# Row order of the MoE down-projection weights in SBUF, and the matching unit order of the transposed activations

A Trainium2 kernel in raw Bass, reviewed for correctness before it was run.

## The reference

~~~python
import math
import jax, jax.numpy as jnp
from jax import lax
import numpy as np
D_MODEL = 1024
BATCH = 1
SEQ = 256
DEPTH = 2
HEAD_DIM = 64
ROPE_THETA = 10000.0
EPS = 1e-6
SWA_WIDTH = D_MODEL // 2
SWA_Q_HEADS = SWA_WIDTH // HEAD_DIM
SWA_KV_HEADS = SWA_Q_HEADS // 4
SWA_GROUP = SWA_Q_HEADS // SWA_KV_HEADS
WINDOW = 128
BLOCK = 128
DIFF_V_DIM = 2 * HEAD_DIM
DIFF_WIDTH = D_MODEL - SWA_WIDTH
DIFF_HEADS = DIFF_WIDTH // DIFF_V_DIM
MIX_WIDTH = SWA_WIDTH + DIFF_WIDTH
COL_QA = SWA_Q_HEADS * HEAD_DIM
COL_KA = SWA_KV_HEADS * HEAD_DIM
COL_VA = SWA_KV_HEADS * HEAD_DIM
COL_QD = DIFF_HEADS * 2 * HEAD_DIM
COL_KD = DIFF_HEADS * 2 * HEAD_DIM
COL_VD = DIFF_HEADS * DIFF_V_DIM
IN_COLS = COL_QA + COL_KA + COL_VA + COL_QD + COL_KD + COL_VD
SPLITS = [COL_QA, COL_QA + COL_KA, COL_QA + COL_KA + COL_VA,
          COL_QA + COL_KA + COL_VA + COL_QD,
          COL_QA + COL_KA + COL_VA + COL_QD + COL_KD]
D_FF = 3584
N_EXPERTS = 8
TOP_K = 2
MOE_ROWS = 256
N_DENSE = (DEPTH + 1) // 2
N_MOE = DEPTH // 2
N_MOD = 6
kernel_name = "hybrid_swa_sink_diffattn_moe_adaln_encoder"
def rms_norm(x, g):
    xf = x.astype(jnp.float32)
    y = xf * lax.rsqrt(jnp.mean(xf * xf, axis=-1, keepdims=True) + EPS)
    return (y * g.astype(jnp.float32)).astype(x.dtype)
def rope_tables(positions):
    inv = 1.0 / (ROPE_THETA ** (jnp.arange(0, HEAD_DIM, 2, dtype=jnp.float32) / HEAD_DIM))
    ang = positions.astype(jnp.float32)[..., None] * inv
    return jnp.cos(ang)[:, :, None, :], jnp.sin(ang)[:, :, None, :]
def apply_rope(t, cos, sin):
    t1, t2 = jnp.split(t.astype(jnp.float32), 2, axis=-1)
    return jnp.concatenate([t1 * cos - t2 * sin, t2 * cos + t1 * sin], axis=-1).astype(t.dtype)
def window_attention(q, k, v, sink):
    B, S = q.shape[0], q.shape[1]
    nb = S // BLOCK
    qb = q.reshape(B, nb, BLOCK, SWA_KV_HEADS, SWA_GROUP, HEAD_DIM)
    def band(t):
        tb = t.reshape(B, nb, BLOCK, SWA_KV_HEADS, HEAD_DIM)
        tp = jnp.pad(tb, ((0, 0), (1, 1), (0, 0), (0, 0), (0, 0)))
        return jnp.concatenate([tp[:, :-2], tp[:, 1:-1], tp[:, 2:]], axis=2)
    kb, vb = band(k), band(v)
    q_pos = jnp.arange(S).reshape(nb, BLOCK)
    k_pos = (jnp.arange(nb)[:, None] - 1) * BLOCK + jnp.arange(3 * BLOCK)[None, :]
    kp = k_pos[:, None, :]
    valid = (jnp.abs(q_pos[:, :, None] - kp) <= WINDOW) & (kp >= 0) & (kp < S)
    s = jnp.einsum('bnqhgd,bnkhd->bnhgqk', qb, kb,
                   preferred_element_type=jnp.float32) * (HEAD_DIM ** -0.5)
    s = jnp.where(valid[None, :, None, None], s, -jnp.inf)
    sk = sink.astype(jnp.float32).reshape(1, 1, SWA_KV_HEADS, SWA_GROUP, 1, 1)
    m = jnp.maximum(s.max(axis=-1, keepdims=True), sk)
    p = jnp.exp(s - m)
    p = p / (p.sum(axis=-1, keepdims=True) + jnp.exp(sk - m))
    o = jnp.einsum('bnhgqk,bnkhd->bnqhgd', p.astype(v.dtype), vb)
    return o.reshape(B, S, SWA_WIDTH)
def diff_attention(q, k, v, lam, subln_g, lambda_init):
    B, S = q.shape[0], q.shape[1]
    nb = S // BLOCK
    qb = jnp.moveaxis(q.reshape(B, nb, BLOCK, DIFF_HEADS, 2, HEAD_DIM), 1, 0)
    def one_block(q_blk):
        s = jnp.einsum('bqhcd,bkhcd->bhcqk', q_blk, k,
                       preferred_element_type=jnp.float32) * (HEAD_DIM ** -0.5)
        p = jax.nn.softmax(s, axis=-1)
        a = p[:, :, 0] - lam * p[:, :, 1]
        return jnp.einsum('bhqk,bkhe->bqhe', a.astype(v.dtype), v)
    o = lax.map(one_block, qb)
    o = jnp.moveaxis(o, 0, 1).reshape(B, S, DIFF_HEADS, DIFF_V_DIM)
    o = rms_norm(o, subln_g) * (1.0 - lambda_init)
    return o.reshape(B, S, DIFF_WIDTH)
def token_mixer(h, cos, sin, w_in, w_out, sink, lq1, lk1, lq2, lk2, subln_g, lambda_init):
    B, S = h.shape[0], h.shape[1]
    proj = h @ w_in
    qa, ka, va, qd, kd, vd = jnp.split(proj, SPLITS, axis=-1)
    qa = apply_rope(qa.reshape(B, S, SWA_Q_HEADS, HEAD_DIM), cos, sin)
    ka = apply_rope(ka.reshape(B, S, SWA_KV_HEADS, HEAD_DIM), cos, sin)
    va = va.reshape(B, S, SWA_KV_HEADS, HEAD_DIM)
    qd = apply_rope(qd.reshape(B, S, 2 * DIFF_HEADS, HEAD_DIM), cos, sin).reshape(B, S, DIFF_HEADS, 2, HEAD_DIM)
    kd = apply_rope(kd.reshape(B, S, 2 * DIFF_HEADS, HEAD_DIM), cos, sin).reshape(B, S, DIFF_HEADS, 2, HEAD_DIM)
    vd = vd.reshape(B, S, DIFF_HEADS, DIFF_V_DIM)
    lam = (jnp.exp(jnp.sum(lq1.astype(jnp.float32) * lk1.astype(jnp.float32)))
           - jnp.exp(jnp.sum(lq2.astype(jnp.float32) * lk2.astype(jnp.float32))) + lambda_init)
    ya = window_attention(qa, ka, va, sink)
    yd = diff_attention(qd, kd, vd, lam, subln_g, lambda_init)
    return jnp.concatenate([ya, yd], axis=-1) @ w_out
def swiglu(h, w_gate, w_up, w_down):
    return (jax.nn.silu(h @ w_gate) * (h @ w_up)) @ w_down
def moe_swiglu(h, router_w, w_gate, w_up, w_down):
    B, S, D = h.shape
    xt = h.reshape(-1, D)
    N = xt.shape[0]
    logits = jnp.dot(xt, router_w, preferred_element_type=jnp.float32)
    top_val, top_idx = lax.top_k(logits, TOP_K)
    top_w = jax.nn.softmax(top_val, axis=-1)
    flat_e = top_idx.reshape(-1)
    flat_tok = jnp.repeat(jnp.arange(N, dtype=jnp.int32), TOP_K)
    flat_w = top_w.reshape(-1)
    order = jnp.argsort(flat_e)
    sorted_e = flat_e[order]
    counts = jnp.bincount(flat_e, length=N_EXPERTS)
    starts = jnp.cumsum(counts) - counts
    padded = (counts + MOE_ROWS - 1) // MOE_ROWS * MOE_ROWS
    pad_ends = jnp.cumsum(padded)
    pad_starts = pad_ends - padded
    dest = pad_starts[sorted_e] + jnp.arange(N * TOP_K) - starts[sorted_e]
    P = (N * TOP_K + MOE_ROWS - 1) // MOE_ROWS * MOE_ROWS + N_EXPERTS * MOE_ROWS
    n_chunks = P // MOE_ROWS
    buf_tok = jnp.full((P,), N, jnp.int32).at[dest].set(flat_tok[order])
    buf_w = jnp.zeros((P,), jnp.float32).at[dest].set(flat_w[order])
    chunk_e = jnp.minimum(jnp.searchsorted(pad_ends, jnp.arange(n_chunks) * MOE_ROWS, side='right'),
                          N_EXPERTS - 1)
    xs = xt[jnp.minimum(buf_tok, N - 1)].reshape(n_chunks, MOE_ROWS, D)
    def expert_block(args):
        xc, e = args
        return swiglu(xc, w_gate[e], w_up[e], w_down[e])
    ys = lax.map(expert_block, (xs, chunk_e)).reshape(P, D)
    out = jnp.zeros((N, D), ys.dtype).at[buf_tok].add(ys * buf_w[:, None].astype(ys.dtype), mode='drop')
    return out.reshape(B, S, D)
def setup_inputs(seed: int = 0) -> dict:
    key = jax.random.key(seed)
    ks = jax.random.split(key, 24)
    f32 = jnp.float32
    nrm = lambda k, shape, s: jax.random.normal(k, shape, f32) * s
    D, F, E = D_MODEL, D_FF, N_EXPERTS
    return {
        "x": nrm(ks[0], (BATCH, SEQ, D), 1.0),
        "c": nrm(ks[1], (BATCH, D), 1.0),
        "positions": jnp.broadcast_to(jnp.arange(SEQ, dtype=jnp.int32)[None, :], (BATCH, SEQ)),
        "ada_w": nrm(ks[2], (DEPTH, D, N_MOD * D), D ** -0.5),
        "ada_b": nrm(ks[3], (DEPTH, N_MOD * D), 0.02),
        "norm_mix_g": 1.0 + nrm(ks[4], (DEPTH, D), 0.02),
        "norm_ffn_g": 1.0 + nrm(ks[5], (DEPTH, D), 0.02),
        "w_in": nrm(ks[6], (DEPTH, D, IN_COLS), D ** -0.5),
        "w_out": nrm(ks[7], (DEPTH, MIX_WIDTH, D), MIX_WIDTH ** -0.5),
        "sink": nrm(ks[8], (DEPTH, SWA_Q_HEADS), 0.5),
        "lam_q1": nrm(ks[9], (DEPTH, HEAD_DIM), 0.1),
        "lam_k1": nrm(ks[10], (DEPTH, HEAD_DIM), 0.1),
        "lam_q2": nrm(ks[11], (DEPTH, HEAD_DIM), 0.1),
        "lam_k2": nrm(ks[12], (DEPTH, HEAD_DIM), 0.1),
        "subln_g": 1.0 + nrm(ks[13], (DEPTH, DIFF_V_DIM), 0.02),
        "ffn_w_gate": nrm(ks[14], (N_DENSE, D, F), D ** -0.5),
        "ffn_w_up": nrm(ks[15], (N_DENSE, D, F), D ** -0.5),
        "ffn_w_down": nrm(ks[16], (N_DENSE, F, D), F ** -0.5),
        "router_w": nrm(ks[17], (N_MOE, D, E), D ** -0.5),
        "moe_w_gate": nrm(ks[18], (N_MOE, E, D, F), D ** -0.5),
        "moe_w_up": nrm(ks[19], (N_MOE, E, D, F), D ** -0.5),
        "moe_w_down": nrm(ks[20], (N_MOE, E, F, D), F ** -0.5),
        "final_g": 1.0 + nrm(ks[21], (D,), 0.02),
    }
def reference(x, c, positions, ada_w, ada_b, norm_mix_g, norm_ffn_g, w_in, w_out, sink,
              lam_q1, lam_k1, lam_q2, lam_k2, subln_g, ffn_w_gate, ffn_w_up, ffn_w_down,
              router_w, moe_w_gate, moe_w_up, moe_w_down, final_g):
    cos, sin = rope_tables(positions)
    c_act = jax.nn.silu(c)
    for layer in range(DEPTH):
        mod = c_act @ ada_w[layer] + ada_b[layer]
        sh_m, sc_m, g_m, sh_f, sc_f, g_f = [t[:, None, :] for t in jnp.split(mod, N_MOD, axis=-1)]
        lambda_init = 0.8 - 0.6 * math.exp(-0.3 * layer)
        h = rms_norm(x, norm_mix_g[layer]) * (1.0 + sc_m) + sh_m
        x = x + g_m * token_mixer(h, cos, sin, w_in[layer], w_out[layer], sink[layer],
                                  lam_q1[layer], lam_k1[layer], lam_q2[layer], lam_k2[layer],
                                  subln_g[layer], lambda_init)
        h = rms_norm(x, norm_ffn_g[layer]) * (1.0 + sc_f) + sh_f
        if layer % 2 == 0:
            i = layer // 2
            y = swiglu(h, ffn_w_gate[i], ffn_w_up[i], ffn_w_down[i])
        else:
            i = layer // 2
            y = moe_swiglu(h, router_w[i], moe_w_gate[i], moe_w_up[i], moe_w_down[i])
        x = x + g_f * y
    return rms_norm(x, final_g)
_drawn_inputs = setup_inputs
def setup_inputs(seed=0):
    import zlib
    import numpy as np
    out = dict(_drawn_inputs(seed))
    spreads = {}
    factors = {'norm_mix_g': 2.72,
     'sink': 64.0,
     'lam_q1': 4.274,
     'lam_q2': 2.974,
     'subln_g': 3.343,
     'final_g': 7.581}
    for name, (base, spread) in spreads.items():
        noise = np.random.default_rng([zlib.crc32(name.encode()), seed]).standard_normal(out[name].shape)
        drawn = base * np.exp(spread * noise) if base else spread * noise
        out[name] = __import__('jax').numpy.asarray(drawn.astype(out[name].dtype))
    for name, factor in factors.items():
        out[name] = (out[name] * factor).astype(out[name].dtype)
    return out
~~~

## The kernel before

This version passed the check below.

Parts that the change does not touch are left out, as marked.

~~~python
import collections
import math
from contextlib import ExitStack
import numpy as np
import concourse.bass as bass
from concourse import mybir
ALU = mybir.AluOpType
ACT = mybir.ActivationFunctionType
AX_X = mybir.AxisListType.X
F32 = mybir.dt.float32
F32R = mybir.dt.float32r
I32 = mybir.dt.int32
U32 = mybir.dt.uint32
P = 128
D = 1024
SEQ = 256
DEPTH = 2
NT = SEQ // P
KD = D // P
HEAD = 64
HALF = HEAD // 2
EPS = 1e-6
N_WIN = 8
N_DIFF = 4
WIN_WIDTH = 512
IN_COLS = 2304
D_FF = 3584
BLOCK = 512
NB = D_FF // BLOCK
HB = BLOCK // 2
N_EXP = 8
MAX_OVER = 5
SCALE = HEAD ** -0.5
MASKED = -1e30
ROUNDER = 12582912.0
TWO_PI_PARTS = (6.28125, 0.0019350051879882812, 3.0199159819567e-07)
CH = 4096
PART = CH // 2
PARTS = 6
IN_CHUNKS = 5
OUT_CHUNKS = 2
ADA_CHUNKS = 12
RING = 3
SPARE = (RING, RING + 1)
ADA_FIRST = 4
ADA_LATER = [[(layer, n) for n in range(ADA_FIRST, ADA_CHUNKS)] for layer in range(DEPTH)]
ADA_STEP = [0, 1, 2, 3, 4, 5, 6, 7]
ADA_DENSE = [(1, n) for n in range(ADA_FIRST)]
ADA_DENSE_SLOT = [0, 1, 2, 1]
IN_PARTS, OUT_PARTS = 2 * IN_CHUNKS, 2 * OUT_CHUNKS
IN_BASE = [0, IN_PARTS + OUT_PARTS + NB * PARTS]
OUT_BASE = [b + IN_PARTS for b in IN_BASE]
FF_BASE = [b + OUT_PARTS for b in OUT_BASE]
UNITS = 16
PAIRS = UNITS // 2
IN_ORDER = [(0, 0), (1, 0), (0, 1), (1, 1)] + [(c, t) for c in range(2, IN_CHUNKS) for t in range(NT)]
IN_BANK = [0, 1, 2, 3, 4, 5, 6, 7, 0, 1]
OUT_ORDER = [(0, 0), (1, 0), (0, 1), (1, 1)]
OUT_BANK = {(0, 0): 2, (1, 0): 4, (0, 1): 3, (1, 1): 5}
VECS = 7 * KD
LEAD = [(s, a) for s in range(2) for a in (1, 0)]
LEAD_BANK = [(0, 1), (4, 6)]
LEAD_UNITS = [0, 2, 1, 3]
LOGIT_BANK = (4, 6)
TURNS = 2 * NT
TURN_BANK = [[4, 5, 6, 7], [4, 5, 6, 7], [0, 1, 2, 3]]
NPH = 4
WIDE = (1024, 1024, 1024, 512)
HU = 256
GU_CHUNKS = (4, 4, 4, 2)
DOWN_CHUNKS = (2, 2, 2, 1)
RAWS = 9
EARLY = 2
FIRST_USE = (5, 0, 1, 3, 2, 4, 6, 7, 8)
SLOT_RANK = (0, 1, 6, 3, 7, 2, 5, 4)
SLOT_PASSES = ("A", "ABX", "X", "AX", "X", "AB", "X", "A")
GROUPS = ((0,), (1, 2), (3, 4), (5, 6), (7,))
OVER_PASSES = "AB"
PASS_ROWS = {"A": 64, "B": 64, "X": 32}
SLOT_CAP = [sum(PASS_ROWS[c] for c in passes) for passes in SLOT_PASSES]
SLOT_BASE = [sum(SLOT_CAP[:s]) for s in range(N_EXP)]
OVER_BASE = sum(SLOT_CAP)
OVER_CAP = 128
LAST = N_EXP - 1
GROUP_OF = [j for j, group in enumerate(GROUPS) for s in group]
GROUP_CAP = [sum(SLOT_CAP[s] for s in group) for group in GROUPS]
GROUP_BASE = [SLOT_BASE[group[0]] for group in GROUPS]
MOST = max(GROUP_CAP)
GROUP_AT = [0, max(GROUP_CAP[0::2])]
ROWS_WIDE = GROUP_AT[1] + max(GROUP_CAP[1::2])
UNIT_BANKS = {"A": (0, 1), "B": (2, 3), "X": (4,)}
TURN_AT = {"A": 1, "B": 3, "X": 4}
DOWN_AT = ({"A": (5, 0)}, {"A": (5, 0), "B": (6, 0), "X": (7, 0)}, {"X": (7, HU)}, {"A": (5, 0), "X": (7, 0)},
           {"X": (7, HU)}, {"A": (5, 0), "B": (6, 0)}, {"X": (7, 0)}, {"A": (5, 0)})
SHARES_BANK = (2, 4)
DOWN_FREE = (0, 1, 0, 3, 0, 4, 5, 6)
OVER_DOWN_AT = {"A": (5, 0), "B": (6, 0)}
GATHER_BANKS = ((2, 3, 6, 7), (0, 1, 2, 3), (0, 1, 2, 3), (0,))
FIRST_GATHER = (2, 3, 6, 7)
OVER_GATHER = (2, 3)
STEPS = [(s, n) for group in GROUPS for n in range(NPH) for s in group]
# ... lines 102 to 124 left out
CHUNK_PLAN = plan_chunks()
N_CHUNKS = len(CHUNK_PLAN)
OVER_ORDER = ([("gu", 0, i) for i in range(4)] + [("gu", 1, i) for i in range(4)] + [("down", 0, i) for i in range(2)]
              + [("gu", 2, i) for i in range(4)] + [("down", 1, i) for i in range(2)]
              + [("gu", 3, i) for i in range(2)] + [("down", 2, i) for i in range(2)] + [("down", 3, 0)])
OVER_CHUNKS = len(OVER_ORDER)
OVER_RING = 8
ADD_AT = {(2, 0): 0, (3, 0): 1, (4, 0): 2, (5, 0): 3, (6, 0): 4}
ADD_SLOTS = ((0,), (1,), (2,), (3,), (4,), (5, 6), (LAST,))
ADD_BANKS = ((0, 1, 2, 3), (2, 3, 5, 6), (0, 1, 2, 3), (4, 5, 6, 4), (0, 1, 2, 3), (2, 3, 4, 6))
ADD_QUARTERS = ((0, 2), (1, 3))
TOGETHER = len(ADD_BANKS) - 1
ROW_IDS = [(s, c) for s in range(N_EXP) for c in SLOT_PASSES[s]]
LAST_BANK = (2, 3, 6, 7)
TAIL = [("down", LAST, NPH - 2, 0), ("down", LAST, NPH - 2, 1), ("down", LAST, NPH - 1, 0)]
TAIL_PARTS = (2, 2, 4)
TAIL_FIRST = (0, 2, 4)
ROPE_GROUPS = [[(0, 8, 0)], [(0, 2, 4), (256, 4, 6)], [(0, 8, 8)], [(0, 4, 12)], []]
V_GROUPS = [[], [(128, 128, 0)], [], [(256, 256, 128)], [(0, 256, 384)]]
QK_TILES = 14
# ... lines 145 to 161 left out
class OverSlot:
# ... lines 163 to 169 left out
    def loaded(self, *chunk):
        p = OVER_ORDER.index(chunk)
        per = len(range(p % OVER_RING, OVER_CHUNKS, OVER_RING))
        return self.s * (32 * per) + 32 * (p // OVER_RING + 1)
    def used(self, *chunk):
        return self.s * OVER_CHUNKS + (OVER_ORDER.index(chunk) + 1)
# ... lines 176 to 215 left out
def build(nc, x_in, c_in, positions, inv_freq, ada_w, ada_b, mix_g, ffn_g, w_in, w_out, sink,
          lam_q1, lam_k1, lam_q2, lam_k2, subln_g, w_gate, w_up, w_down,
          router_w, moe_gate, moe_up, moe_down, final_g, out):
    plan = plan_ring()
    with ExitStack() as ctx:
# ... lines 221 to 230 left out
        W = place("weights", [P, RING, CH], F32, at_raw)
# ... lines 232 to 250 left out
        m_sgX = place("m_sgX", [P, HU], F32, at + 2048)
        m_actX = place("m_actX", [P, HU], F32, at + 3072)
        maTX = place("m_actTX", [P, 2, P], F32, at + 4096)
        ysbX = place("ysbX", [P, HU], F32, at + 5120)
# ... lines 255 to 261 left out
        E = place("E", [P, 2, 4, SEQ], F32, at + 5120)
        tmp = place("tmp", [P, 2, 512], F32, at + 9216)
        tmp_row = place("tmp_row", [P, 2, 512], F32, at + 13312)
        PT = place("PT", [P, 2, 4, P], F32, at + 13312)
# ... lines 266 to 277 left out
        m_sg = place("m_sg", [P, 4, HU], F32, at)
        m_act = place("m_act", [P, 4, HU], F32, at + 4 * HU * 4)
        maT = place("m_actT", [P, 2, 4, P], F32, at + 8 * HU * 4)
        at_pick = at + 12 * HU * 4
# ... lines 282 to 315 left out
        A = place("A", [P, DEPTH, 2, KD], F32)
# ... lines 317 to 388 left out
        ps = ctx.enter_context(nc.psum_tensor("ps", [P, 8, 512], F32))
        def sem(name):
            return ctx.enter_context(nc.semaphore(name))
# ... lines 392 to 414 left out
        logit_copied, logit_rows = sem("logit_copied"), sem("logit_rows")
        ffn_sq, xt_ps, xt_done = sem("ffn_sq"), sem("xt_ps"), sem("xt_done")
        first_gathered, first_rows = sem("first_gathered"), sem("first_rows")
        gap_ready, gap_exp, chosen_ready, pos_ps = (
            sem("gap_ready"), sem("gap_exp"), sem("chosen_ready"), sem("pos_ps"))
        dve_step, out_ready, out_written = sem("dve_step"), sem("out_ready"), sem("out_written")
        m_loaded = [sem(f"m_loaded{i}") for i in range(RAWS)]
        y_last, half_sq = sem("y_last"), sem("half_sq")
        def signals(name, loaded):
            return Signals(loaded, *(sem(name + what) for what in Signals._fields[1:]))
        over_less, over_picked = sem("over_less"), sem("over_picked")
        main = signals("m_", m_loaded)
        over = signals("o_", [sem(f"o_loaded{i}") for i in range(OVER_RING)])
        tail_loaded = [sem(f"tail_loaded{i}") for i in range(sum(TAIL_PARTS))]
        spread_ready, spread_ps, spread_done = sem("spread_ready"), sem("spread_ps"), sem("spread_done")
        pick_ready, summed, added, last_ps = sem("pick_ready"), sem("summed"), sem("added"), sem("last_ps")
        over_pick, over_summed, over_added = sem("over_pick"), sem("over_summed"), sem("over_added")
        over_marked = sem("over_marked")
        def bias_loads(layer, rounds):
            src = ada_b[layer].rearrange("(r g n) -> g r n", r=3, g=4)
            return [(modrow[32 * g:32 * g + 32, rounds, :], src[g][rounds].partition_broadcast(32))
                    for g in range(4)]
        row_loads = [
            (vecrows[0:KD, :], c_in[0].rearrange("(k p) -> k p", p=P)),
            (vecrows[KD:3 * KD, :], mix_g.rearrange("l (k p) -> (l k) p", p=P)),
            (vecrows[3 * KD:5 * KD, :], ffn_g.rearrange("l (k p) -> (l k) p", p=P)),
            (vecrows[5 * KD:VECS, :], ada_b[0, 0:2 * D].rearrange("(k p) -> k p", p=P)),
        ]
        step_loads = [
            (pos_i[:], positions[0].rearrange("(t p) -> p t", p=P)),
            (inv[:], inv_freq[0].partition_broadcast(P)),
        ]
        const_loads = [
            (sinks[:], sink.rearrange("l h -> (l h)").partition_broadcast(P)),
            (subg[:], subln_g.rearrange("l n -> (l n)").partition_broadcast(P)),
        ] + [(lamv[:, i, :], lam.rearrange("l n -> (l n)").partition_broadcast(P))
             for i, lam in enumerate((lam_q1, lam_k1, lam_q2, lam_k2))]
        CONSTS = 16 * len(const_loads)
        SETUP = 10
        ada_v = ada_w.rearrange("l (q k p) (r n) -> l r q p k n", k=2, p=P, r=3)
        ada_first = ada_w[0].rearrange("(k p) n -> p k n", p=P)
        in_v = w_in.rearrange("l (k p) n -> l p k n", p=P)
        out_v = w_out.rearrange("l (k p) n -> l p k n", p=P)
        def ff_views(g, u, d):
            return (g.rearrange("e (k p) (j n) -> e j p k n", p=P, n=BLOCK),
                    u.rearrange("e (k p) (j n) -> e j p k n", p=P, n=BLOCK),
                    d.rearrange("e (j k p) n -> e j p k n", p=P, k=BLOCK // P))
        dense_v = ff_views(w_gate, w_up, w_down)
        moe_gate_v = moe_gate[0].rearrange("e (k p) n -> e p k n", p=P)
        moe_up_v = moe_up[0].rearrange("e (k p) n -> e p k n", p=P)
        moe_down_v = moe_down[0].rearrange("e (t j p) n -> e t p j n", p=P, j=4)
        def gu_view(t, n):
            return t[:].rearrange("p (k g n) -> p k g n", g=2, n=WIDE[n])
        pair_banks = ps.rearrange("p (a b) n -> p a b n", b=2)
        def wide_passes(passes):
            return sum(c != "X" for c in passes)
        def first_row(k):
            at = (k % 2) * GROUP_CAP[0]
            return ps[:, FIRST_GATHER[k // 2], at:at + GROUP_CAP[0]]
        def gathered_at(n, banks, k):
            per = 512 // n
            return ps[:, banks[k // per], (k % per) * n:(k % per) * n + n]
        hg_ff = [t[:].rearrange("p c (k g n) -> p c k g n", k=4, g=2) for t in (Hg, Lg)]
        def turn_bank(i, one_bank):
            return ps[:, 6, (i % 2) * 2 * P:(i % 2) * 2 * P + 2 * P] if one_bank else ps[:, 6 + i % 2, 0:2 * P]
        def turned_rows(n, i):
            return ps[:, TURN_BANK[n % 3][i], :].rearrange("p (k n) -> p k n", k=4)
        def token_part(a, i):
            t, q = i // 2, i % 2
            return a[:, 4 * q:4 * q + 4, t * P:t * P + P]
        def tmp_part(i):
            return tmp[:, i % 2, :].rearrange("p (k n) -> p k n", k=4)
        def copied(n, i):
            return TURNS * (2 * (n // 3) + (1 if n % 3 else 0)) + i + 1
        def score_rows(par):
            return ps[:, 4 + 2 * par:6 + 2 * par, :].rearrange("p h (e n) -> p (h e) n", e=2)
        hd_ff = [t[:].rearrange("p (k n) -> p k n", n=D) for t in (Hd, Ld)]
        def held(slot):
            return W[:, slot, :] if slot < RING else spare[slot][:]
        def halves(hslot):
            return (Hg[:, hslot, :], Lg[:, hslot, :]) if hslot < 2 else (Hd[:], Ld[:])
        def straight_parts(kind, layer, c):
            base = IN_BASE[layer] + 2 * c + (IN_PARTS if kind == "out" else 0)
            n = PART if kind == "out" or c < IN_CHUNKS - 1 else PART // 2
            i = c + (IN_CHUNKS if kind == "out" else 0)
            hslot = 2 if (kind, c) == ("out", 1) else i % 2
            for h in range(2):
                if hslot == 2:
                    freed = 0
                elif i >= 2:
                    freed = base + h - 3
                elif layer:
                    freed = FF_BASE[0] + PARTS * (NB - 1) + 2 * i + h + 1
                else:
                    freed = 0
                yield base + h, plan[(kind, layer, c)][0], hslot, h * n, n, freed
        block = ctx.enter_context(nc.Block())
        def lead_block(n):
            s, a = LEAD[n]
            return (ps[:, LEAD_BANK[s][0], a * P:a * P + P], modrow[:, 0, (2 * a + s) * P:(2 * a + s) * P + P],
                    ps[:, LEAD_BANK[s][1], a * P:a * P + P])
        COLUMN_ROUNDS = [(), ((0, 1, 6), (0, 2, 7)), ((1, 0, 7),), ((1, 1, 6), (1, 2, 7))]
        NEW_KINDS = [[], [(0, (2, 6))], [(1, (0, 2))], [(1, (2, 6))]]
        @block.sync
        def _(sp):
            def free(holder):
# ... lines 521 to 527 left out
                else:
                    sp.wait_ge(hi_done, value)
                    sp.wait_ge(lo_done, value)
            def load(name, dst, src):
                slot, holder, _ = plan[name]
                free(holder)
                sp.dma_start(dst, src).then_inc(w_loaded[slot], 16)
            def ada(chunks):
                for layer, n in chunks:
# ... lines 537 to 550 left out
                     ada_first[:, :, at:at + 512])
            def columns_in(layer):
                for c in range(IN_CHUNKS) if layer else range(2, IN_CHUNKS):
                    n = 512 if c < IN_CHUNKS - 1 else 256
                    slot = plan[("in", layer, c)][0]
                    load(("in", layer, c), W[:, slot, 0:KD * n].rearrange("p (k n) -> p k n", k=KD),
                         in_v[layer, :, :, 512 * c:512 * c + n])
            def columns_out(layer, c):
                slot = plan[("out", layer, c)][0]
                load(("out", layer, c), W[:, slot, :].rearrange("p (k n) -> p k n", k=KD),
                     out_v[layer, :, :, 512 * c:512 * c + 512])
            def mixer(layer):
                columns_in(layer)
                columns_out(layer, 0)
                ada(ADA_LATER[layer])
                if layer:
                    early_chunks()
                columns_out(layer, 1)
            def dense():
                gate_v, up_v, down_v = dense_v
                with sp.Fori(0, NB) as j:
                    for c in range(2):
                        value = j * PARTS + (FF_BASE[0] - PARTS + 2 * c + 2)
                        sp.wait_ge(hi_done, value)
                        sp.wait_ge(lo_done, value)
                        dst = W[:, c, :].rearrange("p (k g n) -> p k g n", k=4, g=2)
                        for g, view in enumerate((gate_v, up_v)):
                            src = view[0, bass.ds(j, 1), :, 4 * c:4 * c + 4, :]
                            sp.dma_start(dst[:, :, g, :], src.rearrange("b p k n -> p (b k) n")).then_inc(
                                w_loaded[c], 16)
                    value = j * PARTS + FF_BASE[0]
                    sp.wait_ge(hi_done, value)
                    sp.wait_ge(lo_done, value)
                    src = down_v[0, bass.ds(j, 1), :, :, :]
                    sp.dma_start(W[:, 2, :].rearrange("p (k n) -> p k n", n=D),
                                 src.rearrange("b p k n -> p (b k) n")).then_inc(w_loaded[2], 16)
            def load_chunk(z, sig, e, kind, n, i):
                b = z.buffer(kind, n, i)
                if kind == "gu":
                    per = CH // (2 * WIDE[n])
                    dst = gu_view(raw[b], n)
                    for g, view in enumerate((moe_gate_v, moe_up_v)):
                        src = view[bass.ds(e, 1), :, per * i:per * i + per, 1024 * n:1024 * n + WIDE[n]]
                        sp.dma_start(dst[:, :, g, :], src.rearrange("a p k n -> p (a k) n")).then_inc(
                            sig.loaded[b], 16)
                elif sig is main and (kind, z.s, n, i) in TAIL:
                    at = TAIL.index((kind, z.s, n, i))
                    per = 4 // TAIL_PARTS[at]
                    dst = raw[b][:].rearrange("p (j n) -> p j n", n=D)
                    for h in range(TAIL_PARTS[at]):
                        src = moe_down_v[bass.ds(e, 1), 2 * n + i, :, per * h:per * h + per, :]
                        sp.dma_start(dst[:, per * h:per * h + per, :], src.rearrange("a p j n -> p (a j) n")).then_inc(
                            tail_loaded[TAIL_FIRST[at] + h], 16)
                else:
                    dst = raw[b][:].rearrange("p (j n) -> p j n", n=D)
                    for h in range(2):
                        src = moe_down_v[bass.ds(e, 1), 2 * n + i, :, 2 * h:2 * h + 2, :]
                        sp.dma_start(dst[:, 2 * h:2 * h + 2, :], src.rearrange("a p j n -> p (a j) n")).then_inc(
                            sig.loaded[b], 16)
            def first_free(r):
                if r in (5, 0, 1, 3):
                    sp.wait_ge(ada_used, ADA_CHUNKS + ADA_FIRST + {5: 4, 0: 5, 1: 6, 3: 8}[r])
                elif r == 2:
                    sp.wait_ge(hi_done, OUT_BASE[1] + 4)
                    sp.wait_ge(lo_done, OUT_BASE[1] + 4)
                elif r in (4, 6):
                    sp.wait_ge(parts_used, OUT_BASE[1] + 2)
                else:
                    sp.wait_ge(parts_used, OUT_BASE[1] + 4)
            def overflow():
                any_over = sp.value_load(table[0:1, 1, 0:1], min_val=0, max_val=1)
                with sp.If(any_over > 0):
                    with sp.Fori(0, MAX_OVER) as o:
                        used = sp.value_load(table[0:1, 1, bass.ds(o, 1)], min_val=0, max_val=1)
                        with sp.If(used > 0):
                            e = sp.value_load(table[0:1, 0, bass.ds(o + N_EXP, 1)], min_val=0, max_val=N_EXP - 1)
                            z = OverSlot(o)
                            for p, (kind, n, i) in enumerate(OVER_ORDER):
                                if p < OVER_RING:
                                    sp.wait_ge(main.used, CHUNK_PLAN[("gu", LAST, 0, 0)][0])
                                else:
                                    sp.wait_ge(over.used, z.used(*OVER_ORDER[p - OVER_RING]))
                                load_chunk(z, over, e, kind, n, i)
                            sp.wait_ge(over.used, z.used(*OVER_ORDER[-1]))
                            sp.dma_start(over_mark[0:1, :], inv_freq[0:1, 0:1]).then_inc(over_marked, 16)
            def early_chunks():
                for kind, s, n, i in chunk_order()[:EARLY]:
                    first_free(CHUNK_PLAN[(kind, s, n, i)][1])
                    load_chunk(MainSlot(s), main, N_EXP - 1, kind, n, i)
            def experts():
                expert = {0: N_EXP - 1}
                for kind, s, n, i in chunk_order()[EARLY:]:
                    if (kind, s, n, i) == ("gu", LAST, 0, 0):
                        overflow()
                    if s not in expert:
                        sp.wait_ge(table_ready, 1)
                        r = SLOT_RANK[s]
                        expert[s] = sp.value_load(table[0:1, 0, r:r + 1], min_val=0, max_val=N_EXP - 1)
                    g, b, _, prior = CHUNK_PLAN[(kind, s, n, i)]
                    if prior is None:
                        first_free(b)
                    else:
                        sp.wait_ge(main.used, prior + 1)
                    load_chunk(MainSlot(s), main, expert[s], kind, n, i)
            for dst, src in row_loads:
                sp.dma_start(dst, src).then_inc(rows_loaded, 16)
            lead_ada(0)
            lead_ada(1)
# ... lines 659 to 676 left out
        def _(pool):
# ... lines 678 to 712 left out
            for layer in range(DEPTH):
                norm(2 * layer)
                if layer == 0:
                    pool.wait_ge(cols_ready, 1)
                    for dst, src in const_loads:
                        pool.dma_start(dst, src).then_inc(consts_loaded, 16)
                spread_gate(layer, 0)
                for t in range(NT):
# ... lines 721 to 728 left out
        def _(act):
            for t in range(NT):
                act.dma_start(x[:, t, :], x_in[0, t * P:t * P + P, :]).then_inc(x_loaded, 16)
            for dst, src in step_loads:
                act.dma_start(dst, src, allow_slow_non_contiguous=True).then_inc(steps_loaded, 16)
            act.wait_ge(rows_loaded, 16 * len(row_loads))
            act.activation(vecrows[0:KD, :], vecrows[0:KD, :], ACT.Silu).then_inc(vec_silu, 1)
# ... lines 736 to 822 left out
            def high_part(base, loads, b, i):
                per = 32 if i < 4 else 16
                high(None, i // 2, i // 2, (i % 2) * PART, PART,
                     b * per + (loads[i // 2] + per), b * PARTS + (base + i - 5))
            def dense():
                base, nu = FF_BASE[0], 4
# ... lines 829 to 916 left out
            def overflow():
                any_over = act.value_load(table[0:1, 1, 0:1], min_val=0, max_val=1)
                with act.If(any_over > 0):
                    with act.Fori(0, MAX_OVER) as o:
                        used = act.value_load(table[0:1, 1, bass.ds(o, 1)], min_val=0, max_val=1)
                        with act.If(used > 0):
                            z = OverSlot(o)
# ... lines 924 to 955 left out
            for c in range(2, IN_CHUNKS):
                straight("in", 0, c)
                if c == 3:
                    for dst, src in bias_loads(0, slice(1, 3)):
                        act.dma_start(dst, src).then_inc(bias_loaded, 16)
            act.wait_ge(lam_dot, 1)
            act.activation(lame[:], lams[:], ACT.Exp).then_inc(lam_exp, 1)
# ... lines 963 to 966 left out
            act.wait_ge(bias_loaded, 64)
            for dst, src in bias_loads(1, slice(0, 1)):
                act.dma_start(dst, src).then_inc(bias_loaded, 16)
            attention(0)
            straight("out", 0, 1)
# ... lines 972 to 981 left out
            act.wait_ge(gate_ff, 8 * 16)
            for dst, src in bias_loads(1, slice(1, 3)):
                act.dma_start(dst, src).then_inc(bias_loaded, 16)
            turned_high(2, 0)
            turned_high(2, 1)
# ... lines 987 to 1013 left out
        def _(dve):
# ... lines 1015 to 1221 left out
            def head_out(layer, j):
                u, q, m, t = PAIRS * layer + j, j % 4, pair(2 * j), j // 4
                dve.wait_ge(o_ps, 2 * u + 2)
                dst, src = xn[:, t, m * P:m * P + 2 * P], ps[:, j % 2, 0:2 * P]
                if m < 4:
                    i = dve.tensor_tensor(dst.rearrange("p (e h n) -> p e h n", e=2, h=2),
                                          src.rearrange("p (e h n) -> p e h n", e=2, h=2),
                                          by_unit(rec[:, q, :]).unsqueeze(3).broadcast_to([P, 2, 2, HEAD]), ALU.mult)
                else:
                    i = dve.tensor_tensor(dst.rearrange("p (e n) -> p e n", e=2), src.rearrange("p (e n) -> p e n", e=2),
                                          rec[:, q, 0:2].unsqueeze(2).broadcast_to([P, 2, P]), ALU.mult)
                i.then_inc(o_done, 1)
# ... lines 1234 to 1356 left out
            def gated(sig, z, n):
                a, b = wide_passes(z.passes), 2 if n < NPH - 1 else 1
                dve.wait_ge(sig.silu, z.at(n))
                if "X" in z.passes:
                    w = WIDE[n] // 4
                    i = dve.tensor_tensor(m_actX[:, 0:w], m_sgX[:, 0:w], ps[:, 4, w:2 * w], ALU.mult)
                if a:
                    at = [m.rearrange("p (a b) n -> p a b n", b=2)[:, 0:a, 0:b, :] for m in (m_act, m_sg)]
                    i = dve.tensor_tensor(at[0], at[1], pair_banks[:, 0:a, 0:b, HU:2 * HU], ALU.mult)
                i.then_inc(sig.act, 1)
# ... lines 1367 to 1466 left out
            def overflow():
                any_over = dve.value_load(table[0:1, 1, 0:1], min_val=0, max_val=1)
                with dve.If(any_over > 0):
                    with dve.Fori(0, MAX_OVER) as o:
                        used = dve.value_load(table[0:1, 1, bass.ds(o, 1)], min_val=0, max_val=1)
                        with dve.If(used > 0):
                            z = OverSlot(o)
# ... lines 1474 to 1741 left out
        def _(pe):
# ... lines 1743 to 1774 left out
            def lead_columns(n):
# ... lines 1776 to 1780 left out
                pe.transpose(cols, block, ident[:]).then_inc(cols_ps if n == 3 else lead_turned, 1)
            def lead_project(q, units):
                hslot = q // 2
                off = (q % 2) * PART
                hi, lo = (h[:, off:off + PART].rearrange("p (k n) -> p k n", k=2) for h in halves(hslot))
                wait_part(q)
                for c, t in units:
                    pe.wait_ge(tr_lo, 2 * (q // 2) + t + 1)
                    tok, cols = slice(t * P, t * P + P), slice(512 * c, 512 * c + 512)
# ... lines 1790 to 1810 left out
            def wait_part(q):
                pe.wait_ge(hi_done, q + 1)
                pe.wait_ge(lo_done, q + 1)
            def three(dst, stat_hi, stat_lo, hi, lo, start, stop):
                pe.matmul(dst, stat_hi, hi, start=start, stop=False, skip_group_check=True)
                pe.matmul(dst, stat_hi, lo, start=False, stop=False, skip_group_check=True)
                return pe.matmul(dst, stat_lo, hi, start=False, stop=stop, skip_group_check=True)
            def project(kind, layer, c, t, ks=range(KD)):
                n = 3 * layer + (1 if kind == "out" else 0)
# ... lines 1820 to 1839 left out
            def attention(layer):
                pe.wait_ge(rope_done, 2 * IN_CHUNKS * (layer + 1))
                for m in range(QK_TILES // 2):
                    if m >= 2:
                        s, per = (qkT_even, 4) if m % 2 == 0 else (qkT_odd, 3)
                        pe.wait_ge(s, per * layer + m // 2)
                    for h in range(2):
                        for t in range(NT):
# ... lines 1848 to 2054 left out
                mm.then_inc(first_gathered, 1)
            def gather(sig, count, n, banks):
                pe.wait_ge(sig.pick, count)
                for k in range(KD):
                    for t in range(NT):
                        mm = pe.matmul(gathered_at(n, banks, k), xn[:, t, k * P:k * P + P], pick[:, t, 0:n],
                                       start=(t == 0), stop=(t == NT - 1))
                mm.then_inc(sig.gathered, 1)
            def unit_sums(sig, z, n, between=None):
                per = CH // (2 * WIDE[n])
                parts = [(c, b) for b in range(2 if n < NPH - 1 else 1) for c in z.passes if c != "X"]
                parts += [("X", 0)] if "X" in z.passes else []
                for i in range(GU_CHUNKS[n]):
                    buffer = z.buffer("gu", n, i)
                    pe.wait_ge(sig.loaded[buffer], z.loaded("gu", n, i))
                    if sig is main and (z.s, n) == (0, 0):
                        pe.wait_ge(first_rows, i + 1)
                    weights = gu_view(raw[buffer], n)
                    waited = i > 0 or (n == 0 and (sig is over or z.s == 0))
                    for c, b in parts:
                        bank, r = UNIT_BANKS[c][b], z.rows_at + pass_row(z.passes, c)
                        if not waited and bank in TURN_AT.values():
                            pe.wait_ge(sig.copied, z.at(n) - 1)
                            waited = True
                        rows = PASS_ROWS[c]
                        groups, parts32 = P // rows, rows // 32
                        w = WIDE[n] // 4 if c == "X" else HU
                        for kk in range(per):
                            k = per * i + kk
                            for q in range(4):
                                g, at32 = q // parts32, r + 32 * (q % parts32)
                                at = w * (groups * b + g)
                                mm = pe.matmul(
                                    ps[32 * q:32 * q + 32, bank, 0:2 * w].rearrange("p (g n) -> p g n", g=2),
                                    hX[:, k, at32:at32 + 32], weights[:, kk, :, at:at + w],
                                    start=(k == 0), stop=(k == KD - 1), skip_group_check=True)
                    mm.then_inc(sig.used, 1)
                    if sig is main and (z.s, n) == (0, 0) and i < 2:
                        first_gather(i + 2)
                    if i == 0 and between is not None:
                        between()
                    if sig is main and (z.s, n) == (LAST, NPH - 2):
                        x_to_bank(i)
                    if sig is main and (z.s, n) in ADD_AT and i < 2:
                        add_rows(ADD_AT[(z.s, n)], i)
            def turn_units(sig, z, n):
                pe.wait_ge(sig.act, z.at(n))
                j = 4 if n < NPH - 1 else 2
                for c in z.passes:
                    for q in range(j // 2 if c == "X" else j):
                        src = m_actX[:, q * P:q * P + P] if c == "X" else (
                            m_act[:, 2 * (c == "B") + q // 2, (q % 2) * P:(q % 2) * P + P])
                        mm = pe.transpose(ps[:, TURN_AT[c], q * P:q * P + P], src, ident[:])
                mm.then_inc(sig.turned, 1)
            def down_sums(sig, z, n, chunks=None):
                pe.wait_ge(sig.copied, z.at(n))
                if n == 0 and z.down_free:
                    pe.wait_ge(main.y, z.down_free)
                if n == NPH - 1 and not z.starts:
                    pe.wait_ge(main.y, z.s)
                for i in range(DOWN_CHUNKS[n]) if chunks is None else chunks:
                    buffer = z.buffer("down", n, i)
                    in_tail = sig is main and ("down", z.s, n, i) in TAIL
                    if not in_tail:
                        pe.wait_ge(sig.loaded[buffer], z.loaded("down", n, i))
                    for c in z.passes:
                        rows = PASS_ROWS[c]
                        w = rows * D // P
                        bank, col = z.down_at[c]
                        for j in range(4):
                            q = 4 * i + j
                            if in_tail:
                                at = TAIL.index(("down", z.s, n, i))
                                pe.wait_ge(tail_loaded[TAIL_FIRST[at] + j * TAIL_PARTS[at] // 4], 16)
                            if c != "X":
                                stationary = maT[:, c == "B", 2 * i + j % 2, HEAD * (j // 2):HEAD * (j // 2) + HEAD]
                            elif n < NPH - 1:
                                stationary = maTX[:, q % 2, 32 * (q // 2):32 * (q // 2) + 32]
                            else:
                                stationary = maTX[:, 0, 32 * q:32 * q + 32]
                            for quarter in range(4):
                                g, half = quarter // (rows // 32), quarter % (rows // 32)
                                mm = pe.matmul(ps[32 * quarter:32 * quarter + 32, bank, col:col + w],
                                               stationary[:, 32 * half:32 * half + 32],
                                               raw[buffer][:, D * j + w * g:D * j + w * g + w],
                                               start=(n == 0 and q == 0 and z.starts), stop=(n == NPH - 1 and j == 3),
                                               skip_group_check=True)
                    mm.then_inc(sig.used, 1)
            def rows_to_tokens(z, c, t, q, bank, start, stop):
                if c == "X":
                    rows = slice(32 * q, 32 * q + 32)
                    y = ysbX[rows, :]
                else:
                    rows = slice(HEAD * (q // 2), HEAD * (q // 2) + HEAD)
                    y = ysb[rows, z.down_at[c][0] - 5, HU * (q % 2):HU * (q % 2) + HU]
                return pe.matmul(ps[:, bank, HU * t:HU * t + HU], pickT[c][rows, t, :], y, start=start, stop=stop,
                                 skip_group_check=True)
            def add_rows(e, half):
                if half == 0:
                    pe.wait_ge(pick_ready, e + 1)
                    pe.wait_ge(main.y, ADD_SLOTS[e][-1] + 1)
                elif len(set(ADD_BANKS[e])) < 4:
# ... lines 2157 to 2200 left out
            def overflow():
                any_over = pe.value_load(table[0:1, 1, 0:1], min_val=0, max_val=1)
                with pe.If(any_over > 0):
                    with pe.Fori(0, MAX_OVER) as o:
                        used = pe.value_load(table[0:1, 1, bass.ds(o, 1)], min_val=0, max_val=1)
                        with pe.If(used > 0):
                            z = OverSlot(o)
# ... lines 2208 to 2317 left out
_INS = ["x", "c", "positions", "inv_freq", "ada_w", "ada_b", "norm_mix_g", "norm_ffn_g", "w_in", "w_out",
        "sink", "lam_q1", "lam_k1", "lam_q2", "lam_k2", "subln_g", "ffn_w_gate", "ffn_w_up", "ffn_w_down",
        "router_w", "moe_w_gate", "moe_w_up", "moe_w_down", "final_g"]
def kernel(**inputs):
# ... lines 2322 to 2327 left out
    for name in _INS:
        a = np.ascontiguousarray(data[name])
        arrays[f"in_{name}_dram"] = a
        args.append(nc.dram_tensor(f"in_{name}_dram", a.shape, mybir.dt.from_np(a.dtype), kind="ExternalInput").ap())
    out = nc.dram_tensor("out_0_dram", (1, SEQ, D), F32, kind="ExternalOutput").ap()
# ... lines 2333 to 2336 left out
~~~

## The change

The change makes the loads of expert down weights that take two rows per partition read longer contiguous pieces of DRAM. `moe_down_v` now gives partition `p` the adjacent rows `2p` and `2p + 1` of every 256-row half chunk, so one partition's share of a half chunk is a single run of two rows instead of two runs 128 rows apart. To keep the contraction aligned, `turn_units` transposes every second unit of a 256-unit block, with `q % 2` choosing even or odd units. Buffers, semaphores and the matmuls of `down_sums` stay as they were.

~~~diff
--- before.py
+++ after.py
@@ -461,9 +461,9 @@
                     d.rearrange("e (j k p) n -> e j p k n", p=P, k=BLOCK // P))
         dense_v = ff_views(w_gate, w_up, w_down)
         moe_gate_v = moe_gate[0].rearrange("e (k p) n -> e p k n", p=P)
         moe_up_v = moe_up[0].rearrange("e (k p) n -> e p k n", p=P)
-        moe_down_v = moe_down[0].rearrange("e (t j p) n -> e t p j n", p=P, j=4)
+        moe_down_v = moe_down[0].rearrange("e (t h p r) n -> e t p h r n", p=P, h=2, r=2)
         def gu_view(t, n):
             return t[:].rearrange("p (k g n) -> p k g n", g=2, n=WIDE[n])
         pair_banks = ps.rearrange("p (a b) n -> p a b n", b=2)
         def wide_passes(passes):
@@ -597,15 +597,16 @@
                     at = TAIL.index((kind, z.s, n, i))
                     per = 4 // TAIL_PARTS[at]
                     dst = raw[b][:].rearrange("p (j n) -> p j n", n=D)
                     for h in range(TAIL_PARTS[at]):
-                        src = moe_down_v[bass.ds(e, 1), 2 * n + i, :, per * h:per * h + per, :]
-                        sp.dma_start(dst[:, per * h:per * h + per, :], src.rearrange("a p j n -> p (a j) n")).then_inc(
+                        j = per * h
+                        src = moe_down_v[bass.ds(e, 1), 2 * n + i, :, j // 2, j % 2:j % 2 + per, :]
+                        sp.dma_start(dst[:, j:j + per, :], src.rearrange("a p j n -> p (a j) n")).then_inc(
                             tail_loaded[TAIL_FIRST[at] + h], 16)
                 else:
                     dst = raw[b][:].rearrange("p (j n) -> p j n", n=D)
                     for h in range(2):
-                        src = moe_down_v[bass.ds(e, 1), 2 * n + i, :, 2 * h:2 * h + 2, :]
+                        src = moe_down_v[bass.ds(e, 1), 2 * n + i, :, h, :, :]
                         sp.dma_start(dst[:, 2 * h:2 * h + 2, :], src.rearrange("a p j n -> p (a j) n")).then_inc(
                             sig.loaded[b], 16)
             def first_free(r):
                 if r in (5, 0, 1, 3):
@@ -2101,10 +2102,10 @@
                 pe.wait_ge(sig.act, z.at(n))
                 j = 4 if n < NPH - 1 else 2
                 for c in z.passes:
                     for q in range(j // 2 if c == "X" else j):
-                        src = m_actX[:, q * P:q * P + P] if c == "X" else (
-                            m_act[:, 2 * (c == "B") + q // 2, (q % 2) * P:(q % 2) * P + P])
+                        units = m_actX[:] if c == "X" else m_act[:, 2 * (c == "B") + q // 2, :]
+                        src = units.rearrange("p (m r) -> p r m", r=2)[:, q % 2, :]
                         mm = pe.transpose(ps[:, TURN_AT[c], q * P:q * P + P], src, ident[:])
                 mm.then_inc(sig.turned, 1)
             def down_sums(sig, z, n, chunks=None):
                 pe.wait_ge(sig.copied, z.at(n))
~~~

## The check

The check is the build for the chip, then a run in the instruction-level simulator with its race detector on. The run must end, and the outputs must be finite and agree with the reference within bounds. The ways it can end:

A. it passes
B. a data race: two accesses to the same memory (SBUF, PSUM or DRAM) that nothing orders, a PSUM bank conflict among them
C. a semaphore race: a wait that different increments can meet, or an increment or clear that is not ordered with a wait and can change what the wait sees
D. deadlock or hang: instructions wait on each other for ever, whether the build finds the cycle, the simulator stops, or the run times out
E. NaN or inf turns up in an output or on the way
F. wrong values: finite, but they differ from the reference by more than the check allows
G. a read of memory that was never written or still holds another tile's data, or an access out of bounds
H. the build refuses the kernel: no space, an operand or instruction that the hardware rules do not allow, or a check of the builder such as low-precision accumulation
I. the chip stops the program with an error

## The review, before the run

The change permutes the contraction index of the down projection. It is safe only if the weight row on partition `p` for slice `j` is the unit on partition `p` of the stationary for that `j`, in every pass kind and phase.

**Weights.** The new view `(t h p r)` puts row 512t + 256h + 2p + r at slice j = 2h + r. It was 512t + 128j + p.

**Loads.** The plain branch loads `h` with both `r`. The tail has `per` = 2, 2, 1. With `per` = 2, j is 0 and 2, so the slice is 0:2. With `per` = 1, j is 0 to 3, and `j // 2`, `j % 2` select the right row. Each j still lands in `dst[:, j]`. DMA counts and increments are unchanged, so `loaded` and `tail_loaded` thresholds hold. 3584 = 7·512, so `t` is whole. `(a j)` merges a dimension of size 1, as before.

**Passes A and B, n < 3.** `unit_sums` places unit 512b + 256g + u at partition 64g + row, block b, column u. The transpose for q = 2b + r now takes u = 2m + r. `down_sums` reads index `2 * i + j % 2` and columns `HEAD * (j // 2)`, giving unit 512i + 256(j//2) + 2m + j%2. This matches the weights.

**Passes A and B, n = 3.** Only b = 0 exists, two groups of 256 units, q in {0, 1}. Same match. Overflow slots use only "AB", so they match too.

**Pass X, n < 3.** w = 256, four groups, partition 32g + row holds unit 256g + u. The stationary is `maTX[:, q % 2, 32 * (q // 2):...]` with q = 4i + j, so g = 2i + j//2 and u = 2m + j%2. This matches.

**Pass X, n = 3.** Here `w = WIDE[n] // 4` is 128. `gated` writes only `m_actX[:, 0:w]`, and partition 32g + row, column u holds unit 128g + u. `turn_units` runs `range(j // 2)` = one transpose, q = 0. The old source was columns 0 to 127, and `maTX[:, 0, 32 * q:32 * q + 32]` gave unit 128j + m, matching the old rows.

The new source is `m_actX[:]` split by r = 2, at r = 0: columns 0, 2, …, 254.
- For m < 64 it yields unit 128j + 2m.
- For m ≥ 64 it reads columns 128 to 254, left from an n = 2 step.
- Odd units are never transposed.

The weights expect 256(j//2) + 2m + j%2. For j = 1, m = 0 the weight row is 1 but the stationary holds unit 128. For j = 0, m = 64 the row is 128 but the stationary holds a stale phase-2 activation. Limiting the source to 128 columns would not repair it, because 128-unit groups do not fit a 256-row interleave.

**Reach.** X is the only pass of slots 2, 4 and 6, and the extra pass of slots 1 and 3. Any token there gets one seventh of its 3584-unit contraction wrong, roughly half the size of that expert's output. Such an error is far above fp32 rounding.

**NaN or unwritten reads.** Every group containing X runs n = 0 to 2 first, writing all 256 columns of `m_actX`. The stale data is finite and initialised.

**Races.** The wider read sits in the same transpose behind `pe.wait_ge(sig.act, z.at(n))`. The next full write of `m_actX` also rewrites columns 0 to 127, so the old kernel already had to order it after this transpose. No semaphore was touched.

**Build.** A step of two fp32 elements along the free dimension is an ordinary access pattern. The partition dimension is untouched, and the transpose output is still 128 columns in one bank.

The least trusted place is `units = m_actX[:] if c == "X"` in the last phase. The remaining doubt is whether tokens fall into X passes and how loose the bounds are. Ranks 5 to 7 sit only there, so some almost certainly do.

A 3%, B 1%, C 0%, D 0%, E 1%, F 92%, G 1%, H 2%, I 0%.

Forecast: F

## The result

The version gave wrong values.

~~~text
output 0 (1, 256, 1024): relative error 4.484e-02 (under 2e-2 is asked for); farthest at (0, 212, 356): -3.91275954246521 for 2.724626064300537
~~~

## The repair

A later version passed the same check. Against the failing version:

~~~diff
--- before.py
+++ after.py
@@ -456,19 +456,20 @@
         in_v = w_in.rearrange("l (k p) n -> l p k n", p=P)
         out_v = w_out.rearrange("l (k p) n -> l p k n", p=P)
         def ff_views(g, u, d):
             return (g.rearrange("e (k p) (j n) -> e j p k n", p=P, n=BLOCK),
                     u.rearrange("e (k p) (j n) -> e j p k n", p=P, n=BLOCK),
                     d.rearrange("e (j k p) n -> e j p k n", p=P, k=BLOCK // P))
         dense_v = ff_views(w_gate, w_up, w_down)
         moe_gate_v = moe_gate[0].rearrange("e (k p) n -> e p k n", p=P)
         moe_up_v = moe_up[0].rearrange("e (k p) n -> e p k n", p=P)
-        moe_down_v = moe_down[0].rearrange("e (t h p r) n -> e t p h r n", p=P, h=2, r=2)
+        moe_down_v = [moe_down[0].rearrange(by, p=P, h=2, r=2)
+                      for by in ("e (t h p r) n -> e t p h r n", "e (t h r p) n -> e t p h r n")]
         def gu_view(t, n):
             return t[:].rearrange("p (k g n) -> p k g n", g=2, n=WIDE[n])
         pair_banks = ps.rearrange("p (a b) n -> p a b n", b=2)
         def wide_passes(passes):
             return sum(c != "X" for c in passes)
         def first_row(k):
             at = (k % 2) * GROUP_CAP[0]
             return ps[:, FIRST_GATHER[k // 2], at:at + GROUP_CAP[0]]
         def gathered_at(n, banks, k):
@@ -593,25 +594,25 @@
                         src = view[bass.ds(e, 1), :, per * i:per * i + per, 1024 * n:1024 * n + WIDE[n]]
                         sp.dma_start(dst[:, :, g, :], src.rearrange("a p k n -> p (a k) n")).then_inc(
                             sig.loaded[b], 16)
                 elif sig is main and (kind, z.s, n, i) in TAIL:
                     at = TAIL.index((kind, z.s, n, i))
                     per = 4 // TAIL_PARTS[at]
                     dst = raw[b][:].rearrange("p (j n) -> p j n", n=D)
                     for h in range(TAIL_PARTS[at]):
                         j = per * h
-                        src = moe_down_v[bass.ds(e, 1), 2 * n + i, :, j // 2, j % 2:j % 2 + per, :]
+                        src = moe_down_v[n == NPH - 1][bass.ds(e, 1), 2 * n + i, :, j // 2, j % 2:j % 2 + per, :]
                         sp.dma_start(dst[:, j:j + per, :], src.rearrange("a p j n -> p (a j) n")).then_inc(
                             tail_loaded[TAIL_FIRST[at] + h], 16)
                 else:
                     dst = raw[b][:].rearrange("p (j n) -> p j n", n=D)
                     for h in range(2):
-                        src = moe_down_v[bass.ds(e, 1), 2 * n + i, :, h, :, :]
+                        src = moe_down_v[n == NPH - 1][bass.ds(e, 1), 2 * n + i, :, h, :, :]
                         sp.dma_start(dst[:, 2 * h:2 * h + 2, :], src.rearrange("a p j n -> p (a j) n")).then_inc(
                             sig.loaded[b], 16)
             def first_free(r):
                 if r in (5, 0, 1, 3):
                     sp.wait_ge(ada_used, ADA_CHUNKS + ADA_FIRST + {5: 4, 0: 5, 1: 6, 3: 8}[r])
                 elif r == 2:
                     sp.wait_ge(hi_done, OUT_BASE[1] + 4)
                     sp.wait_ge(lo_done, OUT_BASE[1] + 4)
                 elif r in (4, 6):
@@ -2098,19 +2099,19 @@
                         x_to_bank(i)
                     if sig is main and (z.s, n) in ADD_AT and i < 2:
                         add_rows(ADD_AT[(z.s, n)], i)
             def turn_units(sig, z, n):
                 pe.wait_ge(sig.act, z.at(n))
                 j = 4 if n < NPH - 1 else 2
                 for c in z.passes:
                     for q in range(j // 2 if c == "X" else j):
                         units = m_actX[:] if c == "X" else m_act[:, 2 * (c == "B") + q // 2, :]
-                        src = units.rearrange("p (m r) -> p r m", r=2)[:, q % 2, :]
+                        src = units.rearrange("p (m r) -> p r m" if n < NPH - 1 else "p (r m) -> p r m", r=2)[:, q % 2, :]
                         mm = pe.transpose(ps[:, TURN_AT[c], q * P:q * P + P], src, ident[:])
                 mm.then_inc(sig.turned, 1)
             def down_sums(sig, z, n, chunks=None):
                 pe.wait_ge(sig.copied, z.at(n))
                 if n == 0 and z.down_free:
                     pe.wait_ge(main.y, z.down_free)
                 if n == NPH - 1 and not z.starts:
                     pe.wait_ge(main.y, z.s)
                 for i in range(DOWN_CHUNKS[n]) if chunks is None else chunks:
~~~

## Which parts matter

Each of these was run through the same check:

- only the part of the repair at lines 602 to 602 (from `src = moe_down_v[bass.ds(e, 1), 2 * n + i, :, j // 2, j % 2:j % 2 + pe`) of the failing version: was refused by the build ("IndexError: too many indices for AP: access pattern is 5-dimensional, but 6 were indexed /   line 518, in build: @block.sync /   line 671, in _: experts()")
- only the part of the repair at lines 608 to 608 (from `src = moe_down_v[bass.ds(e, 1), 2 * n + i, :, h, :, :]`) of the failing version: was refused by the build ("IndexError: too many indices for AP: access pattern is 5-dimensional, but 6 were indexed /   line 518, in build: @block.sync /   line 671, in _: experts()")
- only the part of the repair at lines 2107 to 2107 (from `src = units.rearrange("p (m r) -> p r m", r=2)[:, q % 2, :]`) of the failing version: gave wrong values ("output 0 (1, 256, 1024): relative error 1.112e-01 (under 2e-2 is asked for); farthest at (0, 55, 242): 10.735175132751465 for 0.25477099418640137")
- the repair without its part at lines 465 to 465 (from `moe_down_v = moe_down[0].rearrange("e (t h p r) n -> e t p h r n", p=P`) of the failing version: was refused by the build ("IndexError: too many indices for AP: access pattern is 5-dimensional, but 6 were indexed /   line 518, in build: @block.sync /   line 671, in _: experts()")
- the repair without its part at lines 2107 to 2107 (from `src = units.rearrange("p (m r) -> p r m", r=2)[:, q % 2, :]`) of the failing version: gave wrong values ("output 0 (1, 256, 1024): relative error 1.102e-01 (under 2e-2 is asked for); farthest at (0, 135, 358): -2.7520413398742676 for -12.285834312438965")

## Why

The fault is in `turn_units`, at pass X in the last phase (`n == NPH - 1`, so `n` = 3). The new weight order also fixes what that pass would have to deliver there.

**What the new weights expect.** The view `"e (t h p r) n -> e t p h r n"` puts row 256(j // 2) + 2p + j % 2 of a 512-row chunk on partition p of slice j. A matching stationary must hold that unit on partition p.

**What pass X holds in phase 3.** `WIDE[3]` is 512, so `w = WIDE[n] // 4` is 128. `gated` writes only `m_actX[:, 0:w]`. Partition 32g + row, column u, holds unit 128g + u. `range(j // 2 if c == "X" else j)` gives one transpose, with q = 0.

The failing lines take `units = m_actX[:]` over all 256 columns and select `[:, q % 2, :]`, which is columns 0, 2, …, 254. `down_sums` then reads `maTX[:, 0, 32 * q:32 * q + 32]` with q = j, since i is 0:

- For m below 64, partition m holds unit 128j + 2m. At j = 0 and j = 2 this equals the weight row. At j = 1 it is 128 + 2m against row 2m + 1, and at j = 3 it is 384 + 2m against 256 + 2m + 1.
- For m from 64 up, the column is 128 to 254, which phase 3 does not write. It still holds an activation of phase 2. In the order of `STEPS`, for slot 1 that is slot 2's activation.

So 128 of the 512 products per row and output column pair correctly and 384 do not. All values are finite and initialised, and no semaphore changed, so the simulator and its race detector have nothing to refuse. Only the comparison fails, with relative error 4.484e-02 against 2e-2.

Passes A and B stay correct in phase 3. Their two transposes split a 256-unit group into even and odd units, as the weights do.

**Why the repair changes the weights too.** In phase 3 pass X has slice j's units only from block j of 128. Two adjacent rows on one partition come from the same block, which that layout cannot serve. Slots 1 and 3 run pass X beside wide passes on the same loaded chunk, so the order must suit both.

**The repair.** `moe_down_v` becomes a list of two views, and both loads pick by `n == NPH - 1`. The second view, `"e (t h r p) n -> e t p h r n"`, is row 512t + 128j + p, the order before the change. `turn_units` uses `"p (r m) -> p r m"` in that phase, so q = 0 is columns 0 to 127 and q = 1 is 128 to 255. Passes A, B and X then all give unit 128j + m. This cures the fault. Phases 0 to 2 keep the new order; phase 3 gives up its longer runs.

**The runs of parts.** The `turn_units` line alone gave 1.112e-01, and the repair without it gave 1.102e-01. Both are worse than the failing version. By the code each leaves weights and stationary in different orders for every pass of phase 3, A and B included. Both sides must therefore change together.

The build refusals say nothing about the fault. There the extra index falls on a single access pattern and consumes dimension `e`, leaving five dimensions for six indices.

**Not settled.** No run isolates pass X, or shows how much of the error comes from stale columns and how much from mispaired units. Nor does any show how many tokens fell into X passes. The lines that copy the transposes into `maTX` are left out.

## On a chip

It would do the same harm on a chip: the instructions are legal and ordered as before, so the matmuls would sum the wrong products and finish with finite wrong outputs. This rests on the code and on the Trainium skill's page "TensorE: Matmul & The Clock Gate", by which a matmul computes `lhsT.T @ rhs`; nothing in it ties a stationary row to the weight row it was meant for. No chip run is shown.

## The review in hindsight

The review named the fault and chose the right letter. The deciding step was to take pass X at n = 3 as a case of its own. It set `w = WIDE[n] // 4` (128) and the single transpose of `range(j // 2)` against a source now written as `m_actX[:]`. It also saw that limiting the source to 128 columns would not do, and the repair agrees: it reverts the weight order for that phase as well.

One figure is too strong. "Any token there gets one seventh of its 3584-unit contraction wrong" counts all 512 units of the last phase. By the review's own mapping, for m below 64 the unit is 128j + 2m and the weight row is 256(j//2) + 2m + j%2. These agree at j = 0 and at j = 2. So 128 of the 512 pairings are right and 384 are wrong. The review tested j = 1 at m = 0 and j = 0 at m = 64, but not j = 0 or j = 2 below 64. The verdict does not depend on it.

## What to carry to other kernels

When a change permutes the contraction index of a matmul, write the unit on partition p for the stationary and the row on partition p for the weights, and compare them for every pass kind and every phase, above all the short last one. When a fixed-width slice becomes a whole-buffer view, check how much of that buffer the current step writes and how many pieces the loop takes. This mispaired contraction was finite and ordered, so only the comparison with the reference objected. Change both sides together: the runs with the last phase's order altered on one side only were worse than the fault itself.
